# A change to a kernel

A Trainium2 kernel in raw Bass. Each change is traced through the code before it is run; then its result is given, and at the end why.

## The inputs

From the reference program:

~~~python
D_MODEL = 1024
BATCH = 1
SEQ = 512
DEPTH = 2
DEC_BATCH = 8
DEC_SEQ = 8
PAST_LEN = 4096
PAGE_SIZE = 128
N_META = 16
N_MIXERS = 2
SC_WIDTH = 3
CF_WIDTH = 31
D_SC = D_MODEL
D_CF = D_MODEL
N_GROUPS = 4
EXPERTS_PER_GROUP = 8
N_EXPERTS = N_GROUPS * EXPERTS_PER_GROUP
TOP_K = 2
D_EXPERT = D_MODEL // 4
ALPHA = float((2 * DEPTH) ** 0.25)
BETA = float((8 * DEPTH) ** -0.25)
N_A = (DEPTH + 1) // 2
N_B = DEPTH // 2
LN_EPS = 1e-5
kernel_name = "hybrid_shortconv_conformer_hmoe_step"
_drawn_inputs = setup_inputs
def setup_inputs(seed: int = 0) -> dict:
    key = jax.random.key(seed)
    ks = jax.random.split(key, 32)
    f32 = jnp.float32
    nrm = lambda k, shape, s: jax.random.normal(k, shape, f32) * s
    d, F = D_MODEL, D_EXPERT
    return {
        "x_prompt": nrm(ks[0], (BATCH, SEQ, d), 1.0),
        "x_sample": nrm(ks[1], (DEC_BATCH, DEC_SEQ, d), 1.0),
        "state_conv_a": nrm(ks[2], (N_A, DEC_BATCH, SC_WIDTH - 1, D_SC), 1.0),
        "state_conv_b": nrm(ks[3], (N_B, DEC_BATCH, CF_WIDTH - 1, D_CF), 1.0),
        "meta_tokens": nrm(ks[4], (N_META, d), 1.0),
        "sc_w_in": nrm(ks[5], (N_A, d, 3 * D_SC), d ** -0.5),
        "sc_conv_w": nrm(ks[6], (N_A, SC_WIDTH, D_SC), SC_WIDTH ** -0.5),
        "sc_w_out": nrm(ks[7], (N_A, D_SC, d), BETA * D_SC ** -0.5),
        "cf_w_pw1": nrm(ks[8], (N_B, d, 2 * D_CF), d ** -0.5),
        "cf_b_pw1": nrm(ks[9], (N_B, 2 * D_CF), 0.02),
        "cf_conv_w": nrm(ks[10], (N_B, CF_WIDTH, D_CF), CF_WIDTH ** -0.5),
        "cf_conv_b": nrm(ks[11], (N_B, D_CF), 0.02),
        "cf_ln_g": 1.0 + nrm(ks[12], (N_B, D_CF), 0.02),
        "cf_ln_b": nrm(ks[13], (N_B, D_CF), 0.02),
        "cf_w_pw2": nrm(ks[14], (N_B, D_CF, d), BETA * D_CF ** -0.5),
        "cf_b_pw2": nrm(ks[15], (N_B, d), 0.02),
        "ln1_g": 1.0 + nrm(ks[16], (DEPTH, d), 0.02),
        "ln1_b": nrm(ks[17], (DEPTH, d), 0.02),
        "ln2_g": 1.0 + nrm(ks[18], (DEPTH, d), 0.02),
        "ln2_b": nrm(ks[19], (DEPTH, d), 0.02),
        "rt_group_w": nrm(ks[20], (DEPTH, d, N_GROUPS), d ** -0.5),
        "rt_group_b": nrm(ks[21], (DEPTH, N_GROUPS), 0.01),
        "rt_expert_w": nrm(ks[22], (DEPTH, d, N_EXPERTS), d ** -0.5),
        "rt_expert_b": nrm(ks[23], (DEPTH, N_EXPERTS), 0.01),
        "moe_w_gate": nrm(ks[24], (DEPTH, N_EXPERTS, d, F), d ** -0.5),
        "moe_w_up": nrm(ks[25], (DEPTH, N_EXPERTS, d, F), d ** -0.5),
        "moe_w_down": nrm(ks[26], (DEPTH, N_EXPERTS, F, d), BETA * F ** -0.5),
    }
def setup_inputs(seed=0):
    import zlib
    import numpy as np
    out = dict(_drawn_inputs(seed))
    spreads = {}
    factors = {'cf_conv_b': 5.497,
     'cf_ln_g': 17.641,
     'cf_ln_b': 37.373,
     'cf_b_pw2': 16.217,
     'rt_group_b': 114.414,
     'rt_expert_b': 6.693}
    for name, (base, spread) in spreads.items():
        noise = np.random.default_rng([zlib.crc32(name.encode()), seed]).standard_normal(out[name].shape)
        drawn = base * np.exp(spread * noise) if base else spread * noise
        out[name] = __import__('jax').numpy.asarray(drawn.astype(out[name].dtype))
    for name, factor in factors.items():
        out[name] = (out[name] * factor).astype(out[name].dtype)
    return out
~~~

## The kernel

This version passes the check below. Parts that the changes do not touch are left out, as marked.

~~~python
from contextlib import ExitStack
import concourse.bass as bass
from concourse import mybir
ALU = mybir.AluOpType
ACT = mybir.ActivationFunctionType
F32 = mybir.dt.float32
F32R = mybir.dt.float32r
I32 = mybir.dt.int32
U32 = mybir.dt.uint32
BF16 = mybir.dt.bfloat16
AX = mybir.AxisListType.X
P = 128
# ... lines 13 to 15 left out
def build_decoder_step(nc, x_prompt, x_sample, state_a, state_b, meta, sc_w_in, sc_conv_w, sc_w_out,
# ... lines 17 to 19 left out
    _, SEQ, D = x_prompt.shape
    NS, DS, _ = x_sample.shape
    META = meta.shape[0]
    DEPTH, E, _, F = w_gate.shape
    G = rg_w.shape[2]
    EG = E // G
    KA, KB = sc_conv_w.shape[1], cf_conv_w.shape[1]
    HA, HB = KA - 1, KB - 1
    NP = META + SEQ
    T = NP + NS * DS
    NT = -(-T // P)
    ROWS = [min(P, T - t * P) for t in range(NT)]
    C = D // P
# ... lines 33 to 42 left out
    R = P // 2
# ... lines 44 to 60 left out
    with ExitStack() as ctx:
        def sb(name, shape, dt=F32):
            return ctx.enter_context(nc.sbuf_tensor(name, shape, dt))
        def sem(name):
            return ctx.enter_context(nc.semaphore(name))
        ps = ctx.enter_context(nc.psum_tensor("ps", [P, 8, BANK], F32))
        B_TURN, B_RANK, B_LOGIT = 6, 4, 5
# ... lines 68 to 75 stand in the diff
        assert C * T + DIAGS * P + C * SB >= SLOT
        at = SHARED * SLOT
# ... lines 78 to 83 left out
        KC = C // 2
# ... lines 85 to 92 left out
        w_hi = rounded("w_hi", [P, 2, KC, P], 2 * C * T)
        w_lo = rounded("w_lo", [P, 2, KC, P], 2 * C * T + 2 * KC * P)
        work = arena[:, ARENA - WORK:ARENA]
# ... lines 96 to 102 stand in the diff
        ones16 = sb("ones16", [P, P], BF16)
        before16 = sb("before16", [P, P], BF16)
        pick16 = sb("pick16", [P, NT, E], BF16)
        ident = sb("ident", [P, P])
        keep_h = sb("keep_h", [P, P])
        ones = sb("ones", [P, P])
        eps = sb("eps", [P, 1])
# ... lines 110 to 115 stand in the diff
        r_goh = sb("r_goh", [P, NT, G])
        pick = sb("pick", [P, 2, NT, E])
        gates = sb("gates", [P, 2, NT])
# ... lines 119 to 140 left out
        mv = sb("mv", [P, NT, 2])
        sd = sb("sd", [P, NT, 2])
# ... lines 143 to 149 left out
        at = C * T
# ... lines 151 to 175 left out
        xT = work[:, D:2 * D].rearrange("p (k n) -> p k n", n=P)
# ... lines 177 to 180 left out
        at = 0
# ... lines 182 to 193 left out
        at = C * T
        gate_y = [[arena[:, at + (2 * t + c) * P:at + (1 + 2 * t + c) * P] for c in range(2)] for t in range(NT)]
        assert C * T + 2 * NT * P <= 2 * NCH * UNIT
# ... lines 197 to 202 stand in the diff
        r_over = work[:, 1536:1536 + E * CAP].rearrange("p (e i) -> p e i", i=CAP)
# ... lines 204 to 214 left out
        x_dram = nc.dram_tensor("x_rows_dram", (T, D), F32).ap()
        y_dram = nc.dram_tensor("y_rows_dram", (PAIRS, D), F32).ap()
        def sc_tap(k, j): return cvec[:, k * C + j:k * C + j + 1]
        def bias_a(j): return cvec[:, KA * C + j:KA * C + j + 1]
        def bias_g(j): return cvec[:, KA * C + C + j:KA * C + C + j + 1]
# ... lines 220 to 231 stand in the diff
        x_stored = sem("x_stored")
# ... lines 233 to 236 left out
        rows_act = sem("rows_act")
# ... lines 238 to 243 left out
        mixer_slots_used = sem("mixer_slots_used")
        h_turned = sem("h_turned")
        hT_act, hT_dve = sem("hT_act"), sem("hT_dve")
# ... lines 247 to 256 left out
        state_turned, state_act, state_out = sem("state_turned"), sem("state_act"), sem("state_out")
        proj_done, z_done = sem("proj_done"), sem("z_done")
# ... lines 259 to 261 left out
        ln_gained, ln_done = sem("ln_gained"), sem("ln_done")
        logits_done, logits_read = sem("logits_done"), sem("logits_read")
        exp_in, exp_out = sem("exp_in"), sem("exp_out")
# ... lines 265 to 267 left out
        step_s = sem("dve_step")
        pool_step = sem("pool_step")
        L = range(DEPTH)
# ... lines 271 to 286 left out
        NWIN, NWOUT = C // WIN_BLOCKS, 2
# ... lines 288 to 328 left out
        def record(engine, s, first=0, n=2):
# ... lines 330 to 335 left out
        def _(sp):
# ... lines 337 to 341 left out
            def mixer_pieces(layer, i):
                n = SEQ_MIX[layer] + i
                s = slot(n)
                if layer == 0 and i < NWIN:
                    w = WIN_BLOCKS * P
                    v = s[:, 0:C * 3 * w].rearrange("p (k g c) -> p k g c", k=C, g=3)
                    src = sc_w_in[0].rearrange("(p k) (g c) -> p k g c", k=C, g=3)
                    return [(v[:, :, to, :], src[:, :, g, i * w:(i + 1) * w]) for to, g in ((0, 1), (1, 2), (2, 0))]
                if layer == 1 and i < NPW:
                    nb = min(PW_BLOCKS, C - i * PW_BLOCKS)
                    v = s[:, 0:C * 2 * nb * P].rearrange("p (k g c) -> p k g c", k=C, g=2)
                    src = cf_w1[0].rearrange("(p k) (g c) -> p k g c", k=C, g=2)
                    c0 = i * PW_BLOCKS * P
                    return [(v[:, :, to, :], src[:, :, g, c0:c0 + nb * P]) for to, g in ((0, 1), (1, 0))]
                half = i - (NWIN if layer == 0 else NPW)
# ... lines 357 to 359 left out
            def load_expert(layer, r, number=None):
# ... lines 361 to 369 left out
                for dst, src in ((s[:, 0:u], w_gate[layer, e1].rearrange("e (p k) f -> p (e k f)", k=C)),
                                 (s[:, u:2 * u], w_up[layer, e1].rearrange("e (p k) f -> p (e k f)", k=C)),
                                 (s[:, 2 * u:3 * u], w_down[layer, e1].rearrange("e (p k) d -> p (e k d)", k=FK))):
                    sp.dma_start(dst, src, **cond).then_inc(slot_loaded[r % SLOTS], 16)
            def wait_copied(layer, upto):
                duos = (upto + 1) // 2
                sp.wait_ge(gu_ready[layer], NCH * duos + 1)
                sp.wait_ge(dn_ready[layer], FK * duos + 1)
            def pass_on(n):
                sp.wait_ge(slot_loaded[place(n)], given[place(n)])
# ... lines 380 to 387 stand in the diff
                sp.dma_start(lnp[:, 0, :], ln1_g[0].partition_broadcast(P)).then_inc(lnp_loaded, 16)
                sp.dma_start(lnp[:, 1, :], ln1_b[0].partition_broadcast(P)).then_inc(lnp_loaded, 16)
            for layer in L:
                if layer > 0:
                    sp.wait_ge(tab_ready, layer)
                for i in range(MIX_SLOTS[layer] + SLOTS):
# ... lines 394 to 397 left out
                    if place(n) == SHARED:
                        sp.wait_ge(mixer_slots_used, sum(MIX_SLOTS[:layer + 1]))
                    if m is not None and place(n) != SHARED:
# ... lines 401 to 404 left out
                        else:
                            used = sum(MIX_SLOTS[:layer]) + m - SEQ_MIX[layer] + 1
                            sp.wait_ge(mixer_slots_used, used)
                    if n == 1:
                        for t in range(NT):
                            sp.wait_ge(h_loaded[t], 16 if 0 < t < NT - 1 else 32)
# ... lines 411 to 418 left out
                sp.wait_ge(tab_ready, layer + 1)
                base = list(given)
                with sp.Fori(1, E // SLOTS) as g:
                    for r in range(SLOTS):
                        behind = (r - LAG) % SLOTS
                        sofar = g * 48 - 48 + base[behind] if r < LAG else g * 48 + base[behind]
                        sp.wait_ge(slot_loaded[behind], sofar)
                        sp.sem_inc(weights_ready, 1)
# ... lines 427 to 434 left out
            for t in range(NT):
                sp.wait_ge(ln_done, NT * (2 * DEPTH - 1) + t + 1)
# ... lines 437 to 439 left out
                sp.dma_start(y_prompt[0, r0:r0 + hi - lo, :], h[lo:hi, t, :]).then_inc(out_stored, 16)
                if t == NT - 1:
                    sp.dma_start(y_sample.rearrange("s t d -> (s t) d"), h[META:ROWS[t], t, :]).then_inc(out_stored, 16)
            sp.wait_ge(out_stored, 16 * (NT + 1))
        @block.scalar
        def _(act):
# ... lines 446 to 452 left out
            def load_ln_params(i):
                gp, bp = ((ln1_g, ln1_b), (ln2_g, ln2_b))[i % 2]
                act.dma_start(lnp[:, 0, :], gp[i // 2].partition_broadcast(P)).then_inc(lnp_loaded, 16)
                act.dma_start(lnp[:, 1, :], bp[i // 2].partition_broadcast(P)).then_inc(lnp_loaded, 16)
# ... lines 457 to 467 stand in the diff
                last.then_inc(hT_act, 1)
            def split_hi(p):
                act.wait_ge(weights_ready, p.n + 1)
                for c in range(2):
# ... lines 472 to 474 left out
                    nc.scalar.copy(w_hi[:, i % 2], raw_chunk(p, c)).then_inc(w_hi_ready, 1)
            def scale_h(t, signal):
                nc.scalar.mul(h[0:ROWS[t], t, :], h[0:ROWS[t], t, :], ALPHA).then_inc(signal, 1)
            def deviation(m):
                t, n = m % NT, ROWS[m % NT]
                act.wait_ge(var_ready, m + 1)
                nc.scalar.activation(sd[0:n, t, 0:1], mv[0:n, t, 1:2], ACT.Sqrt, bias=eps[0:n, 0:1]).then_inc(sd_ready, 1)
# ... lines 482 to 489 left out
            def experts(l):
                act.wait_ge(tab_ready, l + 1)
                last = last_duo(act)
                def copy_xT(s):
                    act.wait_ge(x_turned[l], s + 1)
                    nc.scalar.copy(xT_e.rearrange("p (b k) n -> p b (k n)", b=2),
                                   ps[:, B_TURN:B_TURN + 2, :]).then_inc(xT_ready[l], 1)
# ... lines 497 to 527 left out
            for p in PRODUCTS[0]:
                split_hi(p)
                if p.index == 1:
                    act.wait_ge(rows_turned, 1)
                    nc.scalar.copy(cvec[:], ps[:, B_ROWS, 0:NV + KB * C])
                    nc.scalar.copy(hist_a[:].rearrange("p c n -> p (c n)"),
                                   ps[:, B_ROWS + 1, 0:C * NS * HA]).then_inc(rows_act, 1)
# ... lines 535 to 543 left out
                nc.scalar.copy(c_sb[j % 2].rearrange("p (a n) -> p a n", a=2),
                               ps[:, pair:pair + 2, 0:HALF]).then_inc(c_copied, 1)
            state_rows(0, SA)
            act.dma_start(new_a_prompt[0, 0], stage[0:HA, :]).then_inc(state_out, 16)
# ... lines 548 to 578 stand in the diff
                act.wait_ge(ln_done, (i + 2) * NT)
                load_ln_params(i + 2)
# ... lines 581 to 598 left out
                def keep_state(j, new):
                    u = glu_of[j]
                    nc.scalar.copy(keep[:, j, 0:HB], u[:, NP:WB])
                    nc.scalar.copy(keep[:, j, HB:SB].rearrange("p (s r) -> p s r", r=DS), new).then_inc(keep_b, 1)
# ... lines 603 to 661 left out
                act.dma_start(new_b_sample[0, :, HB - DS:HB, :], stage[HB:SB, :]).then_inc(state_out, 16)
# ... lines 663 to 667 left out
            act.wait_ge(state_out, 16 * 5)
        @block.gpsimd
        def _(pool):
            done = [0]
            def step(ins):
                done[0] += 1
                ins.then_inc(pool_step, 1)
                pool.wait_ge(pool_step, done[0])
# ... lines 676 to 692 left out
            for v in (sc_conv_w[0].rearrange("k (j c) -> (k j) c", c=P),
# ... lines 694 to 700 stand in the diff
            taps = cf_conv_w[0].rearrange("k (j c) -> (k j) c", c=P)
            for i in range(2):
                pool.dma_start(cfrows[i], taps[i * KBR:(i + 1) * KBR, :]).then_inc(rows_loaded, 16)
            pool.dma_start(harows, state_a[0].rearrange("s r d -> (s r) d")).then_inc(rows_loaded, 16)
            step(nc.gpsimd.iota(ids[:].bitcast(I32), pattern=[[1, 2], [2 * P, NT]], base=1, channel_multiplier=2))
            step(nc.gpsimd.tensor_copy(ids[:], ids[:].bitcast(I32)))
            for c in range(2):
                nc.gpsimd.tensor_tensor(ids[:, c], ids[:, c], valid[:], ALU.mult).then_inc(iota_made, 1)
            def split_lo(p):
# ... lines 710 to 714 left out
                if p.frees:
                    pool.wait_ge(w_lo_ready, i + 1)
                    pool.sem_inc(mixer_slots_used, 1)
            def experts(l):
# ... lines 719 to 731 left out
                pool.wait_ge(x_stored, 16 * NT * (l + 1))
# ... lines 733 to 738 left out
                with pool.Fori(0, last - 1) as s:
                    pool.wait_ge(x_turned[l], s + 2)
                    load_x(s + 2)
# ... lines 742 to 747 stand in the diff
                                                ALU.mult).then_inc(gates_laid, 1)
                store_y(last)
            pool.wait_ge(consts_made, 1)
            nc.gpsimd.tensor_scalar(keep_h[:], ident[:], ALPHA, None, ALU.mult).then_inc(alpha_laid, 1)
            for layer in L:
                if layer == 1:
                    pool.wait_ge(b2_loaded, 16)
                    for t in range(NT):
                        n = ROWS[t]
                        pool.wait_ge(h_mul, t + 1)
                        nc.gpsimd.tensor_tensor(h[0:n, t, :], h[0:n, t, :], stage[0:n, :], ALU.add).then_inc(h_scaled, 1)
# ... lines 759 to 763 left out
        def _(pe):
            pe.wait_ge(consts_made, 3)
            pe.wait_ge(zeros_made, 1)
            def turn_h(m):
                t, n = m % NT, ROWS[m % NT]
# ... lines 769 to 775 stand in the diff
                last.then_inc(h_turned, 1)
            def product_T(p, pair, done):
# ... lines 778 to 793 left out
                pe.sem_inc(w_used, 1)
            def product_plain(p, pair, done):
# ... lines 796 to 801 left out
                last.then_inc(done, 1)
# ... lines 803 to 847 stand in the diff
                    pe.wait_ge(ln_gained, NT * (2 * layer + 1) + t - 2)
                for half in range(2):
                    nc.tensor.matmul(ps[0:n, bank + half, :], keep_h[0:n, 0:n], h[0:n, t, half * DH:(half + 1) * DH],
                                     start=True, stop=False)
            def combine(layer, t):
                n, bank = ROWS[t], z_bank(t)
# ... lines 854 to 861 left out
            def combine_all(layer):
# ... lines 863 to 867 left out
                for t in range(NT):
                    if t >= 3:
                        alpha_h(layer, t)
# ... lines 871 to 880 stand in the diff
                    for u in range(t + 1):
# ... lines 882 to 888 left out
                pe.wait_ge(z_done, 2 * NT * (layer + 1))
# ... lines 890 to 899 left out
            def experts(l):
# ... lines 901 to 909 left out
                def gate_up(s, first):
# ... lines 911 to 913 left out
                    for c in range(NCH):
                        pe.wait_ge(gu_ready[l], NCH * s + (c + 2))
                        for i in range(2):
                            k = 2 * c + i
                            for x in range(2):
                                own = slice(x * R, (x + 1) * R)
# ... lines 920 to 923 left out
                def down(s, first):
# ... lines 925 to 927 left out
                    for k in range(FK):
                        pe.wait_ge(dn_ready[l], FK * s + (k + 2))
                        for half in range(2):
                            for x in range(2):
                                own = slice(x * R, (x + 1) * R)
# ... lines 933 to 942 left out
                pe.wait_ge(z_done, 2 * NT * (l + 1))
                pe.sem_inc(dn_used[l], 1)
# ... lines 945 to 957 left out
            for t in range(NT):
                pe.wait_ge(h_loaded[t], 16 if 0 < t < NT - 1 else 32)
                turn_h(t)
# ... lines 961 to 967 stand in the diff
                for j in range(C):
                    n = NS * HA
                    last = nc.tensor.transpose(ps[:, B_ROWS + 1, j * n:(j + 1) * n], harows[:, j * P:(j + 1) * P], ident[0:n, 0:n])
                last.then_inc(rows_turned, 1)
            for p in PRODUCTS[0]:
# ... lines 973 to 975 left out
                if p.index == 3:
                    pe.wait_ge(rows_act, 1)
# ... lines 978 to 981 left out
            for j in range(C):
                last = nc.tensor.transpose(ps[0:SA, 4 + j // 4, (j % 4) * P:(j % 4 + 1) * P], keep[:, j, 0:SA], ident[:])
            last.then_inc(state_turned, 1)
            pe.wait_ge(a_mixed, C)
            mixer_tail(0)
# ... lines 987 to 993 stand in the diff
                    pe.wait_ge(hist_read, i)
                for j in range(C):
                    last = nc.tensor.transpose(ps[:, 6 + j // 4, (j % 4) * NHB:(j % 4 + 1) * NHB],
                                               hb_rows[:, j * P:(j + 1) * P], ident[0:NHB, 0:NHB])
                last.then_inc(hist_turned, 1)
            def conv_taps(k0, k1):
# ... lines 1000 to 1013 left out
                if k1 == KB:
                    pe.wait_ge(diag_used, KB)
                    pe.sem_inc(pe_conv_done, 1)
# ... lines 1017 to 1057 left out
        def _(dve):
            done = [0]
            def step(ins):
                done[0] += 1
                ins.then_inc(step_s, 1)
                dve.wait_ge(step_s, done[0])
            nc.vector.memset(ones[:], 1.0)
            nc.vector.memset(ones16[:], 1.0)
            nc.vector.memset(eps[:], LN_EPS)
            nc.vector.memset(logit[:], 0.0)
            nc.vector.memset(scan[:], 0.0)
            nc.vector.memset(tab[:], 0)
# ... lines 1070 to 1080 stand in the diff
                    at = (slice(None), slice(i * KC, (i + 1) * KC), slice(t * P, t * P + n))
                    last = nc.vector.tensor_tensor(hT_lo[at], src, hT_hi[at].bitcast(F32), ALU.subtract)
                last.then_inc(hT_dve, 1)
            def aggregate(m):
                t, n = m % NT, ROWS[m % NT]
                nc.vector.bn_aggr(mv[0:n, t, :], bn[0:n, t].rearrange("p a b -> p (a b)")).then_inc(var_ready, 1)
            def ln_stats(m, halves):
                t, n = m % NT, ROWS[m % NT]
                for i in range(2):
# ... lines 1090 to 1117 stand in the diff
                    for half in range(2):
                        i = 2 * NT * layer + 2 * t + half
                        dve.wait_ge(proj_done, i + 1)
                        x = h[0:n, t, half * DH:(half + 1) * DH]
                        nc.vector.tensor_tensor(x, ps[0:n, 2 * (t % 2) + half, :], x, ALU.add).then_inc(z_done, 1)
# ... lines 1123 to 1135 stand in the diff
            def cut_ids():
                dve.wait_ge(iota_made, 9)
# ... lines 1138 to 1143 left out
            def route(layer):
                dve.wait_ge(logits_read, NT * (layer + 1))
# ... lines 1146 to 1148 left out
                gmax, gi, gsum, gp, m1, i1, m2, i2, dm, ex, den, w1 = small[0:12]
# ... lines 1150 to 1152 left out
                tt = nc.vector.tensor_tensor
                step(nc.vector.tensor_reduce(gmax, gl, AX, ALU.max))
                tt(r_g[:, 0], gl, over(gmax, G), ALU.subtract).then_inc(exp_in, 1)
# ... lines 1156 to 1164 left out
                for src, m, i, oh in ((sel, m1, i1, oh0), (sel2, m2, i2, oh1)):
# ... lines 1166 to 1170 left out
                    if src is sel:
                        step(nc.vector.scalar_tensor_tensor(out=sel2, in0=oh, scalar=-3.0e38, in1=sel,
                                                            op0=ALU.mult, op1=ALU.add))
                tt(dm, m2, m1, ALU.subtract).then_inc(exp_in, 1)
                step(tt(r_goh[:], r_goh[:], over(valid[:], G), ALU.mult))
                for c, oh in ((0, oh0), (1, oh1)):
                    ins = tt(pick[:, c].rearrange("p t (g e) -> p t g e", g=G),
                             r_goh[:].unsqueeze(3).to_broadcast([P, NT, G, EG]),
# ... lines 1179 to 1191 stand in the diff
                nc.vector.memset(cnt[:, 2, 0:EARLY], 1.0)
                nc.vector.tensor_scalar(cnt[:, 2, EARLY:E], cnt[:, 0, EARLY:E], 0.0, None, ALU.is_gt)
                step(tt(r_over, cnt[:, 0, :].unsqueeze(2).to_broadcast([P, E, CAP]),
                        steps[:].unsqueeze(1).to_broadcast([P, E, CAP]), ALU.is_gt))
                step(nc.vector.tensor_reduce(cnt[:, 1, :], r_over, AX, ALU.add))
                step(nc.vector.tensor_copy(scan[:, 0, :, H:], cnt[:, 1:3]))
                src, by = 0, 1
                while by < E:
                    step(tt(scan[:, 1 - src, :, H:], scan[:, src, :, H:], scan[:, src, :, H - by:H + E - by], ALU.add))
                    src, by = 1 - src, 2 * by
# ... lines 1202 to 1219 left out
                tt(r_low[:], iota_n[:].unsqueeze(1).to_broadcast([P, 2 * NT, P]),
                   poshf[:, 0].unsqueeze(2).to_broadcast([P, 2 * NT, P]), ALU.is_equal).then_inc(places_ready, 1)
# ... lines 1222 to 1243 left out
                step(nc.vector.tensor_reduce(duos, begun, AX, ALU.add))
                for i in range(2):
                    nc.vector.tensor_scalar(tab[:, T_LAST + i:T_LAST + i + 1], duos, float(i + 1), None, ALU.subtract)
                dve.wait_ge(cols_turned, layer + 1)
# ... lines 1248 to 1253 stand in the diff
                def copy_gu(s, ranks, first):
# ... lines 1255 to 1265 left out
                def multiply(s, first):
# ... lines 1267 to 1269 left out
                    nc.vector.tensor_tensor(hid, silu_sb, ps[:, B_GU, F:2 * F], ALU.mult).then_inc(hid_done[l], 1)
# ... lines 1271 to 1273 left out
                dve.sem_inc(gu_ready[l], 1)
# ... lines 1275 to 1288 left out
            def combine(layer):
                for t in range(NT):
                    m = NT * (2 * layer + 1) + t
                    dve.wait_ge(combined, NT * layer + t + 1)
                    halves = ps[0:ROWS[t], z_bank(t):z_bank(t) + 2, :]
# ... lines 1294 to 1297 left out
            dve.wait_ge(rows_act, 1)
            for i in range(2):
                step(nc.vector.memset(u_in[i][:, 0:HA], 0.0))
            for j in range(C):
# ... lines 1302 to 1323 left out
                nc.vector.tensor_tensor(m[:, 0:HALF], ps[:, pair, 0:HALF], acc_a[:, 0:HALF], ALU.mult)
                nc.vector.tensor_tensor(m[:, HALF:NP], ps[:, pair + 1, 0:PH], acc_a[:, HALF:NP], ALU.mult)
                sampled = work[:, 2 * LA + 2 * T + WA:2 * LA + 2 * T + LA]
                ins = nc.vector.tensor_tensor(seqs(m[:, NP:T], DS), seqs(ps[:, pair + 1, PH:HALF], DS),
# ... lines 1328 to 1333 stand in the diff
            combine(0)
# ... lines 1335 to 1339 left out
            def gate(j):
# ... lines 1341 to 1350 left out
                for out, in0, in1 in (
                        (u[:, HB:HB + HALF], ps[:, pair, 0:HALF], sg[:, 0:HALF]),
                        (u[:, HB + HALF:WB], ps[:, pair + 1, 0:PH], sg[:, HALF:NP]),
                        (new, seqs(ps[:, pair + 1, PH:HALF], DS), seqs(sg[:, NP:T], DS))):
# ... lines 1355 to 1360 stand in the diff
                sums = (seqs(mixT[:, j, :], DS), seqs(odd_taps, DS))
                dve.wait_ge(spread, DVE_CONVS.index(j) + 1)
                for k in range(KB):
# ... lines 1364 to 1366 left out
                    out, src = sums[k % 2], v[:, :, k:k + DS]
# ... lines 1368 to 1379 left out
                nc.vector.tensor_tensor(mixT[:, j, :], mixT[:, j, :], odd_taps, ALU.add).then_inc(conv_step, 1)
                taken += 1
                dve.wait_ge(conv_step, taken)
                dve.sem_inc(conv_done, 1)
            dve.wait_ge(pe_conv_read, 1)
            dve.wait_ge(sums_done, 1)
            for a, own in enumerate(halves_of):
                nc.vector.tensor_scalar(mean_sb[:, own], ps[:, B_SUM + a, 0:HALF], 1.0 / D, None, ALU.mult).then_inc(centred, 1)
            dve.wait_ge(vars_done, 1)
            for a, own in enumerate(halves_of):
                dve.wait_ge(mean_squared, a + 1)
                nc.vector.scalar_tensor_tensor(out=rstd_sb[:, own], in0=ps[:, B_VAR + a, 0:HALF], scalar=1.0 / D,
                                               in1=odd_taps[:, own], op0=ALU.mult, op1=ALU.subtract).then_inc(centred, 1)
# ... lines 1393 to 1430 left out
~~~

## The check

Each version is built for the chip and then run in the instruction-level simulator with its race detector on. The run must end, and the outputs must be finite and agree with the reference within bounds. A version can fail by a data race, a semaphore race, a deadlock, NaN or inf, wrong values, a read of memory that it has not written, or a refusal by the build. The simulator fills memory that was never written with NaN and refuses most reads of bytes that still belong to an earlier tile.

## Change 1, to the kernel above

~~~diff
--- before.py
+++ after.py
@@ -68,8 +68,6 @@
         B_GU, B_HIDT, B_Y = 0, 1, 2
         def turn_bank(m):
             return B_TURN - 2 * (m % 4) if m < NT else B_TURN
-        def turned_by_dve(m):
-            return m if m <= 2 * NT else max(2 * NT, m - NT)
         B_ROWS = 6
         DIAGS = 8
         ring = sb("ring", [P, SHARED * SLOT + C * T + DIAGS * P + C * SB])
@@ -96,7 +94,7 @@
         stage = sb("stage", [P, D])
         lnp = sb("lnp", [P, 2, D])
         hist_a = sb("hist_a", [P, C, NS * HA])
-        NV = KA * C + 2 * C + 3 * C
+        NV = KA * C + 2 * C + 3 * C + 2 * DEPTH * C
         cvec = sb("cvec", [P, NV + KB * C])
         rw = sb("rw", [P, DEPTH, C, G + E])
         rb = sb("rb", [P, DEPTH, G + E])
@@ -110,6 +108,7 @@
         iota_p = sb("iota_p", [P, 2])
         iota_m = sb("iota_m", [P, EG])
         valid = sb("valid", [P, NT])
+        fold = sb("fold", [P, DEPTH, 2, G + E])
         logit = sb("logit", [P, NT, G + E])
         r_small = sb("r_small", [P, 24, NT])
         r_g = sb("r_g", [P, 3, NT, G])
@@ -197,6 +196,7 @@
         def z_bank(t):
             return (4, 0, 2)[t % 3]
         assert len(picked) == NT and C * T + DIAGS * P + C * SB >= 6 * D
+        rb_k = pick[:].rearrange("p c t e -> p (c t e)")[:, 0:C * (G + E)].rearrange("p (k g) -> p k g", k=C)
         r_e = work[:, 0:6 * NT * EG].rearrange("p (i t e) -> p i t e", t=NT, e=EG)
         r_pick = work[:, 512:512 + NT * E].rearrange("p (t e) -> p t e", e=E)
         r_pos = work[:, 1024:1024 + 2 * NT * E].rearrange("p (i t e) -> p i t e", t=NT, e=E)
@@ -220,12 +220,16 @@
         def conv_b(j): return cvec[:, KA * C + 2 * C + j:KA * C + 2 * C + j + 1]
         def cln_g(j): return cvec[:, KA * C + 3 * C + j:KA * C + 3 * C + j + 1]
         def cln_b(j): return cvec[:, KA * C + 4 * C + j:KA * C + 4 * C + j + 1]
+        def ln1_col(l, i): return cvec[:, KA * C + (5 + 2 * l + i) * C:KA * C + (6 + 2 * l + i) * C]
         def cf_tap(k, j): return cvec[:, NV + k * C + j:NV + k * C + j + 1]
         h_turn = h[:].rearrange("p t (q k) -> p t k q", k=C)
         def seqs(ap, width):
             return ap.rearrange("p (s w) -> p s w", w=width)
         h_loaded = [sem(f"h_loaded{t}") for t in range(NT)]
         rows_loaded = sem("rows_loaded")
+        gates_made = sem("gates_made")
+        fold_in, fold_done, fold_read = sem("fold_in"), sem("fold_done"), sem("fold_read")
+        z_turned, zT_ready = sem("z_turned"), sem("zT_ready")
         router_loaded = sem("router_loaded")
         lnp_loaded = sem("lnp_loaded")
         b2_loaded = sem("b2_loaded")
@@ -380,8 +384,8 @@
                 sp.sem_inc(weights_ready, 1)
             def load_router():
                 for l in L:
-                    sp.dma_start(rw[:, l, :, 0:G], rg_w[l].rearrange("(p k) g -> p k g", k=C)).then_inc(router_loaded, 16)
-                    sp.dma_start(rw[:, l, :, G:G + E], re_w[l].rearrange("(p k) e -> p k e", k=C)).then_inc(router_loaded, 16)
+                    sp.dma_start(rw[:, l, :, 0:G], rg_w[l].rearrange("(k p) g -> p k g", k=C)).then_inc(router_loaded, 16)
+                    sp.dma_start(rw[:, l, :, G:G + E], re_w[l].rearrange("(k p) e -> p k e", k=C)).then_inc(router_loaded, 16)
                     sp.dma_start(rb[:, l, 0:G], rg_b[l].partition_broadcast(P)).then_inc(router_loaded, 16)
                     sp.dma_start(rb[:, l, G:G + E], re_b[l].partition_broadcast(P)).then_inc(router_loaded, 16)
                 sp.dma_start(new_b_sample[0, :, 0:HB - DS, :], state_b[0, :, DS:HB, :]).then_inc(state_out, 16)
@@ -457,11 +461,9 @@
             def copy_hT(m):
                 t, n = m % NT, ROWS[m % NT]
                 act.wait_ge(h_turned, m + 1)
-                for i in range(1 if m // NT % 2 else 2):
+                for i in range(2):
                     src = ps[:, turn_bank(m) + i, :].rearrange("p (k n) -> p k n", n=P)[:, :, 0:n]
-                    if m // NT % 2:
-                        last = nc.scalar.copy(xT[:, 0:KC, 0:n], src)
-                    elif m >= NT:
+                    if m >= NT:
                         last = nc.scalar.copy(hT[:, i * KC:(i + 1) * KC, t * P:t * P + n], src)
                     else:
                         last = nc.scalar.copy(hT_hi[:, i * KC:(i + 1) * KC, t * P:t * P + n], src)
@@ -548,31 +550,39 @@
             act.dma_start(new_a_sample[0].rearrange("s r d -> (s r) d"), stage[HA:SA, :]).then_inc(state_out, 16)
             for layer in L:
                 i = 2 * layer
-                for t in range(NT + 1):
+                def copy_zT(t, half):
+                    n = ROWS[t]
+                    act.wait_ge(z_turned, 2 * NT * layer + 2 * t + half + 1)
+                    src = ps[:, B_TURN + half, :].rearrange("p (k n) -> p k n", n=P)[:, :, 0:n]
+                    nc.scalar.copy(xT[:, half * KC:(half + 1) * KC, 0:n], src).then_inc(zT_ready, 1)
+                def store_x(t):
+                    n = ROWS[t]
+                    act.wait_ge(ln_done, i * NT + t + 1)
+                    act.dma_start(x_dram[t * P:t * P + n, :], h[0:n, t, :]).then_inc(x_stored, 16)
+                for t in range(NT):
                     if t >= 1:
-                        act.wait_ge(ln_done, i * NT + t)
-                        n = ROWS[t - 1]
-                        act.dma_start(x_dram[(t - 1) * P:(t - 1) * P + n, :], h[0:n, t - 1, :]).then_inc(x_stored, 16)
-                        copy_hT((i + 1) * NT + t - 1)
-                    if t < NT:
-                        deviation(i * NT + t)
-                act.wait_ge(ln_done, (i + 1) * NT)
-                load_ln_params(i + 1)
-                if layer == 0:
-                    act.wait_ge(state_out, 16 * 3)
-                    act.dma_start(stage[:], cf_b2[0].partition_broadcast(P)).then_inc(b2_loaded, 16)
+                        copy_zT(t - 1, 1)
+                        store_x(t - 1)
+                    copy_zT(t, 0)
+                    deviation(i * NT + t)
+                copy_zT(NT - 1, 1)
                 for r in range(2):
                     act.wait_ge(exp_in, 2 * layer + r + 1)
                     if r == 0:
                         nc.scalar.activation(r_g[:, 2], r_g[:, 0], ACT.Exp).then_inc(exp_out, 1)
                     else:
                         nc.scalar.activation(r_small[:, 9], r_small[:, 8], ACT.Exp).then_inc(exp_out, 1)
+                store_x(NT - 1)
+                load_ln_params(i + 1)
+                if layer == 0:
+                    act.wait_ge(state_out, 16 * 3)
+                    act.dma_start(stage[:], cf_b2[0].partition_broadcast(P)).then_inc(b2_loaded, 16)
                 experts(layer)
                 for t in range(NT + 1):
                     if t < NT:
                         deviation((i + 1) * NT + t)
                     if layer == 0 and t >= 1:
-                        copy_hT((i + 2) * NT + t - 1)
+                        copy_hT(NT + t - 1)
                         scale_h(t - 1, h_mul)
                 if layer == DEPTH - 1:
                     continue
@@ -694,7 +704,8 @@
                       cf_b1[0:1].rearrange("o (j c) -> (o j) c", c=P),
                       cf_conv_b[0:1].rearrange("o (j c) -> (o j) c", c=P),
                       cf_ln_g[0:1].rearrange("o (j c) -> (o j) c", c=P),
-                      cf_ln_b[0:1].rearrange("o (j c) -> (o j) c", c=P)):
+                      cf_ln_b[0:1].rearrange("o (j c) -> (o j) c", c=P),
+                      *(v[l:l + 1].rearrange("o (j c) -> (o j) c", c=P) for l in L for v in (ln1_g, ln1_b))):
                 n = v.shape[0]
                 pool.dma_start(vrows[at:at + n, :], v).then_inc(rows_loaded, 16)
                 at += n
@@ -742,6 +753,7 @@
                     store_y(s)
                 store_y(last - 1)
                 pool.wait_ge(products_over, l + 1)
+                pool.wait_ge(gates_made, l + 1)
                 for t in range(NT):
                     for c in range(2):
                         nc.gpsimd.tensor_scalar(gate_y[t][c], ident[:], gates[:, c, t:t + 1], None,
@@ -769,7 +781,7 @@
                 before = m - 3 if m < NT else m
                 if before >= 1:
                     pe.wait_ge(hT_act, before)
-                    pe.wait_ge(hT_dve, turned_by_dve(before))
+                    pe.wait_ge(hT_dve, min(before, NT))
                 for k in range(C):
                     last = nc.tensor.transpose(ps[:, turn_bank(m) + k // 4, (k % 4) * P:(k % 4) * P + n],
                                                h_turn[0:n, t, k, :], ident[0:n, 0:n])
@@ -803,45 +815,64 @@
                 if p.frees:
                     pe.wait_ge(done, p.index + 1)
                     pe.sem_inc(mixer_slots_used, 1)
-            def project(layer, t, half):
+            def project(layer, t, half, js):
                 n = ROWS[t]
                 n0 = SEQ_MIX[layer] + MIX_SLOTS[layer] - 2
                 w = slot(n0 + half)[:, 0:C * DH].rearrange("p (j n) -> p j n", j=C)
                 pe.wait_ge(weights_ready, n0 + half + 1)
                 if layer == 1:
                     pe.wait_ge(b_mixed, C if t * P + n <= HALF else 2 * C)
-                for j in range(C):
+                for j in js:
                     last = nc.tensor.matmul(ps[0:n, 2 * (t % 2) + half, :], mixT[:, j, t * P:t * P + n],
                                             w[:, j, :], start=(j == 0), stop=(j == C - 1))
-                last.then_inc(proj_done, 1)
-            def route(layer, t):
+                if j == C - 1:
+                    last.then_inc(proj_done, 1)
+            def turn_z(layer, t, half):
                 n = ROWS[t]
-                m = NT * (2 * layer + 1) + t
-                pe.wait_ge(hT_act, m + 1)
-                pe.wait_ge(hT_dve, turned_by_dve(m + 1))
+                pe.wait_ge(z_done, 2 * NT * layer + 2 * t + half + 1)
+                if half == 0 and t == 0:
+                    pe.wait_ge(fold_read, layer + 1)
+                if t >= 1:
+                    pe.wait_ge(zT_ready, 2 * NT * layer + 2 * (t - 1) + half + 1)
+                for k in range(KC):
+                    at = (half * KC + k) * P
+                    last = nc.tensor.transpose(ps[:, B_TURN + half, k * P:k * P + n], h[0:n, t, at:at + P], ident[0:n, 0:n])
+                last.then_inc(z_turned, 1)
+            def route(layer, t, half):
+                n = ROWS[t]
+                pe.wait_ge(zT_ready, 2 * NT * layer + 2 * t + half + 1)
+                if half == 0 and t >= 1:
+                    pe.wait_ge(logits_read, NT * layer + t)
                 w = G + E
-                for k in range(C):
+                for k in range(half * KC, (half + 1) * KC):
                     last = nc.tensor.matmul(ps[0:n, B_LOGIT, t * w:(t + 1) * w], xT[:, k, 0:n],
                                             rw[:, layer, k, :], start=(k == 0), stop=(k == C - 1))
-                last.then_inc(logits_done, 1)
+                if half == 1:
+                    last.then_inc(logits_done, 1)
+            def fold_norm(layer):
+                pe.wait_ge(fold_in, layer + 1)
+                nc.tensor.matmul(ps[:, B_TURN, 0:C * (G + E)], ones[:], rb_k.rearrange("p k g -> p (k g)"), start=True, stop=True)
+                nc.tensor.matmul(ps[:, B_TURN + 1, 0:C * (G + E)], ones[:], rw[:, layer].rearrange("p k g -> p (k g)"),
+                                 start=True, stop=True).then_inc(fold_done, 1)
             def mixer_tail(layer):
-                def turn(t):
-                    pe.wait_ge(ln_done, NT * 2 * layer + t + 1)
-                    turn_h(NT * (2 * layer + 1) + t)
+                fold_norm(layer)
                 for t in range(NT):
                     if t >= 2:
                         pe.wait_ge(z_done, 2 * NT * layer + 2 * (t - 1))
-                    project(layer, t, 0)
+                    project(layer, t, 0, range(C))
                     if t >= 1:
-                        turn(t - 1)
-                    project(layer, t, 1)
-                    if t == NT - 1:
-                        pe.wait_ge(proj_done, 2 * NT * (layer + 1))
-                        pe.sem_inc(mixer_slots_used, 2)
+                        turn_z(layer, t - 1, 1)
+                    project(layer, t, 1, range(KC))
                     if t >= 1:
-                        route(layer, t - 1)
-                turn(NT - 1)
-                route(layer, NT - 1)
+                        route(layer, t - 1, 0)
+                        route(layer, t - 1, 1)
+                    turn_z(layer, t, 0)
+                    project(layer, t, 1, range(KC, C))
+                pe.wait_ge(proj_done, 2 * NT * (layer + 1))
+                pe.sem_inc(mixer_slots_used, 2)
+                route(layer, NT - 1, 0)
+                turn_z(layer, NT - 1, 1)
+                route(layer, NT - 1, 1)
             def alpha_h(layer, t):
                 n, bank = ROWS[t], z_bank(t)
                 if t >= 3:
@@ -871,10 +902,10 @@
                     combine(layer, t)
                     if layer == 0 and t >= 1:
                         pe.wait_ge(ln_done, NT + t)
-                        turn_h(2 * NT + t - 1)
+                        turn_h(NT + t - 1)
                 if layer == 0:
                     pe.wait_ge(ln_done, NT + NT)
-                    turn_h(3 * NT - 1)
+                    turn_h(2 * NT - 1)
             def rank(layer):
                 pe.wait_ge(picks_ready, layer + 1)
                 for t in range(NT):
@@ -961,7 +992,7 @@
             pe.wait_ge(hT_act, NT)
             pe.wait_ge(hT_dve, NT)
             def turn_rows():
-                pe.wait_ge(rows_loaded, 16 * 8)
+                pe.wait_ge(rows_loaded, 16 * (8 + 2 * DEPTH))
                 nc.tensor.transpose(ps[:, B_ROWS, 0:NV], vrows, ident[0:NV, 0:NV])
                 for i in range(2):
                     nc.tensor.transpose(ps[:, B_ROWS, NV + i * KBR:NV + (i + 1) * KBR], cfrows[i], ident[0:KBR, 0:KBR])
@@ -987,7 +1018,7 @@
             rank(0)
             experts(0)
             combine_all(0)
-            pe.wait_ge(hT_act, 3 * NT)
+            pe.wait_ge(hT_act, 2 * NT)
             def turn_history(i):
                 pe.wait_ge(hist_loaded, 16 * (i + 1))
                 if i:
@@ -1070,11 +1101,6 @@
             nc.vector.memset(stage[:], 0.0).then_inc(zeros_made, 1)
             def copy_hT(m):
                 t, n = m % NT, ROWS[m % NT]
-                if m // NT % 2:
-                    dve.wait_ge(h_turned, m + 1)
-                    src = ps[:, B_TURN + 1, :].rearrange("p (k n) -> p k n", n=P)[:, :, 0:n]
-                    nc.vector.tensor_copy(xT[:, KC:C, 0:n], src).then_inc(hT_dve, 1)
-                    return
                 dve.wait_ge(hT_act, m + 1)
                 for i in range(2):
                     src = ps[:, turn_bank(m) + i, :].rearrange("p (k n) -> p k n", n=P)[:, :, 0:n]
@@ -1090,28 +1116,55 @@
                     ins = nc.vector.bn_stats(bn[0:n, t, i, :], halves[:, i, :])
                 step(ins)
                 aggregate(m)
-            def ln_apply(m, halves):
+            def ln_gain(m, halves):
                 t, n = m % NT, ROWS[m % NT]
                 x = h[0:n, t, :].rearrange("p (a c) -> p a c", a=2)
-                gain, shift = [lnp[0:n, i, :].rearrange("p (a c) -> p a c", a=2) for i in range(2)]
+                gain = lnp[0:n, 0, :].rearrange("p (a c) -> p a c", a=2)
                 dve.wait_ge(var_ready, m + 1)
                 dve.wait_ge(lnp_loaded, 32 * (m // NT + 1))
                 nc.vector.scalar_tensor_tensor(out=x, in0=halves, scalar=mv[0:n, t, 0:1], in1=gain,
                                                op0=ALU.subtract, op1=ALU.mult).then_inc(ln_gained, 1)
+            def ln_rstd(m):
+                t, n = m % NT, ROWS[m % NT]
                 dve.wait_ge(sd_ready, m + 1)
                 step(nc.vector.reciprocal(sd[0:n, t, 1:2], sd[0:n, t, 0:1]))
+            def ln_shift(m):
+                t, n = m % NT, ROWS[m % NT]
+                x = h[0:n, t, :].rearrange("p (a c) -> p a c", a=2)
+                shift = lnp[0:n, 1, :].rearrange("p (a c) -> p a c", a=2)
                 dve.wait_ge(ln_gained, m + 1)
                 nc.vector.scalar_tensor_tensor(out=x, in0=x, scalar=sd[0:n, t, 1:2], in1=shift,
                                                op0=ALU.mult, op1=ALU.add).then_inc(ln_done, 1)
+            def ln_apply(m, halves):
+                ln_gain(m, halves)
+                ln_rstd(m)
+                ln_shift(m)
             def read_logits(layer, t):
                 n, w = ROWS[t], G + E
+                own = logit[0:n, t, :]
                 dve.wait_ge(logits_done, NT * layer + t + 1)
+                step(nc.vector.scalar_tensor_tensor(out=own, in0=fold[0:n, layer, 1, :], scalar=mv[0:n, t, 0:1],
+                                                    in1=ps[0:n, B_LOGIT, t * w:(t + 1) * w], op0=ALU.mult, op1=ALU.add))
+                nc.vector.scalar_tensor_tensor(out=own, in0=own, scalar=sd[0:n, t, 1:2], in1=fold[0:n, layer, 0, :],
+                                               op0=ALU.mult, op1=ALU.add).then_inc(logits_read, 1)
+            def lay_fold(layer):
                 dve.wait_ge(router_loaded, 16 * 4 * DEPTH)
-                nc.vector.tensor_tensor(logit[0:n, t, :], ps[0:n, B_LOGIT, t * w:(t + 1) * w],
-                                        rb[0:n, layer, :], ALU.add).then_inc(logits_read, 1)
+                dve.wait_ge(rows_act, 1)
+                gain, shift = [ln1_col(layer, i).unsqueeze(2).to_broadcast([P, C, G + E]) for i in range(2)]
+                step(nc.vector.tensor_tensor(rb_k, rw[:, layer], shift, ALU.mult))
+                nc.vector.tensor_tensor(rw[:, layer], rw[:, layer], gain, ALU.mult).then_inc(fold_in, 1)
+            def read_fold(layer):
+                dve.wait_ge(fold_done, layer + 1)
+                for i in range(2):
+                    src = ps[:, B_TURN + i, 0:C * (G + E)].rearrange("p (k g) -> p g k", k=C)
+                    step(nc.vector.tensor_reduce(fold[:, layer, i, :], src, AX, ALU.add))
+                nc.vector.tensor_scalar(fold[:, layer, 1, :], fold[:, layer, 1, :], -1.0, None, ALU.mult)
+                nc.vector.tensor_tensor(fold[:, layer, 0, :], fold[:, layer, 0, :], rb[:, layer, :], ALU.add).then_inc(fold_read, 1)
+                dve.wait_ge(fold_read, layer + 1)
             def mixer_tail(layer):
-                def turned(t):
-                    copy_hT(NT * (2 * layer + 1) + t)
+                def rows(t):
+                    return h[0:ROWS[t], t, :].rearrange("p (a c) -> p a c", a=2)
+                read_fold(layer)
                 for t in range(NT):
                     m, n = NT * 2 * layer + t, ROWS[t]
                     dve.wait_ge(h_scaled, NT * layer + t + 1)
@@ -1123,13 +1176,15 @@
                         dve.wait_ge(z_done, i + 1)
                         ins = nc.vector.bn_stats(bn[0:n, t, half, :], x)
                         if half == 0 and t >= 1:
-                            turned(t - 1)
+                            dve.wait_ge(z_turned, 2 * NT * layer + 2 * t)
+                            ln_gain(m - 1, rows(t - 1))
+                            ln_shift(m - 1)
+                            read_logits(layer, t - 1)
                     step(ins)
                     aggregate(m)
-                    ln_apply(m, h[0:n, t, :].rearrange("p (a c) -> p a c", a=2))
-                    if t >= 1:
-                        read_logits(layer, t - 1)
-                turned(NT - 1)
+                    ln_rstd(m)
+                dve.wait_ge(z_turned, 2 * NT * (layer + 1))
+                ln_gain(m, rows(NT - 1))
                 read_logits(layer, NT - 1)
             def over(ap, n):
                 return ap.unsqueeze(2).to_broadcast([P, NT, n])
@@ -1179,13 +1234,7 @@
                              oh.unsqueeze(2).to_broadcast([P, NT, G, EG]), ALU.mult)
                 step(ins)
                 tt(pick16[:], pick[:, 0], pick[:, 1], ALU.add).then_inc(picks_ready, 1)
-                dve.wait_ge(exp_out, 2 * layer + 2)
-                step(nc.vector.tensor_reduce(gsum, r_g[:, 2], AX, ALU.add))
-                step(nc.vector.reciprocal(gp, gsum))
-                step(nc.vector.tensor_scalar(den, ex, 1.0, None, ALU.add))
-                step(nc.vector.reciprocal(w1, den))
-                step(tt(gates[:, 0, :], gp, w1, ALU.mult))
-                step(tt(gates[:, 1, :], gates[:, 0, :], ex, ALU.mult))
+                ln_shift(NT * (2 * layer + 1) - 1)
                 dve.wait_ge(ranked, layer + 1)
                 H = E // 2
                 step(nc.vector.tensor_copy(cnt[:, 0, :], ps[:, B_RANK, NT * E:(NT + 1) * E]))
@@ -1248,6 +1297,13 @@
                 nc.vector.tensor_scalar(tab[:, 0:TAB], ps[0:1, B_LOGIT, 0:TAB], -1.0, None, ALU.add)
                 dve.wait_ge(ids_ready, layer + 1)
                 nc.vector.tensor_copy(tab[:, T_EXPERT:T_LAST], ps[0:1, B_LOGIT, TAB:COLS * TAB]).then_inc(tab_ready, 1)
+                dve.wait_ge(exp_out, 2 * layer + 2)
+                step(nc.vector.tensor_reduce(gsum, r_g[:, 2], AX, ALU.add))
+                step(nc.vector.reciprocal(gp, gsum))
+                step(nc.vector.tensor_scalar(den, ex, 1.0, None, ALU.add))
+                step(nc.vector.reciprocal(w1, den))
+                step(tt(gates[:, 0, :], gp, w1, ALU.mult))
+                tt(gates[:, 1, :], gates[:, 0, :], ex, ALU.mult).then_inc(gates_made, 1)
             def experts(l):
                 dve.wait_ge(tab_ready, l + 1)
                 last = last_duo(dve)
@@ -1328,6 +1384,7 @@
                                               seqs(sampled, HA + DS)[:, :, 0:DS], ALU.mult)
                 ins.then_inc(a_mixed, 1)
             cut_ids()
+            lay_fold(0)
             mixer_tail(0)
             route(0)
             experts(0)
@@ -1355,6 +1412,7 @@
                     ins = nc.vector.scalar_tensor_tensor(out=out, in0=in0, scalar=bias_a(j), in1=in1,
                                                          op0=ALU.add, op1=ALU.mult)
                 ins.then_inc(glu_done, 1)
+            lay_fold(1)
             gate(0)
             for j in DVE_CONVS:
                 v = window_of[j]
~~~

### Trace

1. Hunks in order.
 - `turned_by_dve` is removed.
 - `NV` grows by 2·DEPTH·C = 32.
 - `fold` [P,2,2,36] is added, and `rb_k` is laid over `pick`.
 - `ln1_col` and the semaphores `gates_made`, `fold_in`, `fold_done`, `fold_read`, `z_turned`, `zT_ready` are added.
 - The router weights are loaded as `(k p)`.
 - ACT `copy_hT` loses its xT case, and the ACT tail loop uses `copy_zT` and `store_x`.
 - Pool loads four more vectors and waits on `gates_made`.
 - PE gets `turn_z`, `fold_norm`, a split `project` and a split `route`. The m indices drop by NT.
 - `rows_loaded` becomes 16·(8+2·DEPTH), and the `hT_act` wait becomes 2·NT.
 - DVE `ln_apply` is split, `read_logits` takes the fold, `lay_fold` and `read_fold` are added, the last `ln_shift` moves into `route`, and the gates are computed after `tab_ready`.

2. Shapes. T = 16+512+64 = 592, NT = 5, ROWS = 128×4 and 80, C = 8, G+E = 36. `rb_k` needs 288 of the 320 floats in `pick`. The old NV is 24+16+24 = 64 and the new one is 96. The rows loaded are 24+16+8+8+8+4·8 = 96. The transposes fill 96+248 = 344 columns of bank 6, within 512. SBUF growth is 576+128 bytes.

3. Is the row count right? The list had five vectors, plus two `cfrows` and one `harows`, which makes 8. Four more make 12 = 8+2·DEPTH. The order is l0 g, l0 b, l1 g, l1 b. `ln1_col(l,i)` starts at 24+(5+2l+i)·8 = 64 for (0,0), which matches. Column k, partition p is channel k·128+p, the same layout as `(k p) g -> p k g`.

4. The algebra. `lay_fold` sets rb_k = W·shift and then W = W·gain. Multiplication by `ones` sums over p, and `tensor_reduce` over `p g k` sums over k. fold0 = Σshift·W + rb and fold1 = −Σgain·W. `read_logits` gives (raw + fold1·mean)·rstd + fold0, which is the router applied to the normalised row. `scalar=mv[...0:1]` is the mean and `sd[...1:2]` is the reciprocal. Only one operand is in PSUM, as the Trainium skill's PSUM page requires.

5. Writers before readers for the fold. DVE waits `router_loaded` 16·4·2 = 128 and `rows_act` 1 before touching `rw` and `cvec`. PE waits `fold_in`, which is attached to the last DVE write. `rb_k` is written before it with `step`. `route` later overwrites `pick` after `read_fold` waited `fold_done`. Could waiting earlier on `router_loaded` block SP? Before, DVE reached that wait at t=1. The only `mixer_slots_used` increment inside the tail comes after all projections, so the earlier wait asks for nothing that the tail used to supply. The position of the `load_router` call is left out.

6. PE, first trips. t=0: project(0,0) fills bank 0 and proj_done is 1. Half of project(0,1) goes to bank 1. `turn_z(0,0)` waits z_done 1 and fold_read 1, then z_turned is 1. The rest of project(0,1) gives proj_done 2. DVE adds half 0 on proj_done 1, so z_done 1 does not need the second half. ACT copies on z_turned 1, then `deviation(0)` waits var_ready 1, which needs proj_done 2. No circle.

7. t=1: project(1,0) gives proj_done 3. `turn_z(0,1)` waits z_done 2 and z_turned is 2. `route(0,0)` and `route(0,1)` wait zT_ready 1 and 2. ACT makes the second after `deviation(0)`. DVE adds half 0 of t=1 (z_done 3), waits z_turned 2, does `ln_gain(0)` and `ln_shift(0)` (ln_done 1), then waits logits_done 1. ACT `store_x(0)` waits ln_done 1, already reachable. `turn_z(1,0)` waits z_done 3 and zT_ready 1. DVE then waits proj_done 4, which PE gives after `turn_z(1,0)`. All move.

8. Middle and last. At t=2, `route(1,0)` waits logits_read 1, given by DVE at t=1. After the loop, `route(4,0)` waits zT_ready 9 and logits_read 4, and `turn_z(4,1)` waits z_done 10 and zT_ready 8. Then z_turned 10 releases ACT's last copy and DVE's last `ln_gain`, and `route(4,1)` waits zT_ready 10. It closes. Layer 1 adds 2·NT = 10 to each `z_done`, `z_turned` and `zT_ready` count, and NT = 5 to `logits_read`.

9. Is the single xT overwritten while PE reads it? `copy_zT(t,0)` waits for the turn issued after both `route(t-1)` parts. The Trainium skill's TensorE page says that matmuls complete in program order, so z_turned 2t+1 covers those reads. `copy_zT(t,1)` waits for a later turn still.

10. Banks. Projection bank reuse at t≥2 waits z_done 2(t−1), exactly the z adds of t−2. Turn banks 6 and 7 wait for zT_ready of the same half of t−1. Bank 5 writes wait for `logits_read`. The accumulations of `project` and `route` stay in different banks, so an interleaved start=True clears no open group's bits; the zero region is one bank.

11. `h`: `ln_gain(t-1)` waits z_turned 2t, both halves turned, before it overwrites z. The last `ln_shift` is in `route`. ACT serves both `exp_in` steps before `store_x(NT-1)`, so its ln_done wait cannot block the exponentials. `load_ln_params(i+1)` follows ln_done of the last tile, so the shift row is still intact. PE `alpha_h` comes after experts, which hang on `tab_ready` and on x rows that pool loads after `x_stored`.

12. hT counts. m is 0..4 and then 5..9. `h_turned` and `hT_act` reach 10, and hT_dve stays at 5 = min(before, NT). `turn_h(5)` waits hT_act 5. The wait 2·NT matches the loop's last copy.

13. Gates. They are computed after `tab_ready` from `r_g[:,2]` and `ex`, and pool waits `gates_made` l+1. Whether a left-out line reuses those small slots cannot be read. r_small has 24 slots and these names take 12.

14. Fold write in banks 6 and 7. Layer 0: PE has waited `a_mixed` C and `fold_in`, which DVE gives after its last pair reads. Layer 1: `lay_fold(1)` runs before `gate(0)`, so fold_in 2 is old by `mixer_tail(1)`, and `b_mixed` is waited only in `project`, after `fold_norm`. Does DVE still read `B_VAR` there? If B_VAR or B_SUM were 6, a missing wait would let PE overwrite the read. The values of `B_SUM` and `B_VAR` and PE's lines just before are left out, so nothing printed convicts it.

15. `read_fold` leaves the negation without its own wait. The Trainium skill says VectorE's queue is strict FIFO but that its drain does not order a same-engine read after a write. `fold_read` is attached to the following instruction and waited, and an intervening op stands between.

16. Weighing. Counts, banks, algebra and buffer reuse close. The riskiest new access is `fold_norm(1)` writing banks 6 and 7: its `fold_in` wait orders the operands, not earlier PSUM readers. For layer 0, `pe.wait_ge(a_mixed, C)` closes it; for layer 1 it rests on left-out lines, and a fault there would be a race. The printed lines favour a pass.

Verdict before the run: it passes the check (chance of passing: 64 in 100).

### Result

The version passed the check.

## Why change 1 passed

A near version failed with a data race:

~~~text
PsumBankConflict: PSUM bank conflict (core 0): PE WRITE(ps) and the earlier DVE READ(ps) both use PSUM bank 5, partitions 0-31, and nothing orders them: the earlier instruction is DVE instruction #166 and engine PE is only synchronized with DVE instructions through #165.
[cut]
~~~

From that version to this one:

~~~diff
--- before.py
+++ after.py
@@ -842,4 +842,6 @@
                 n = ROWS[t]
                 pe.wait_ge(zT_ready, 2 * NT * layer + 2 * t + half + 1)
+                if half == 0 and t >= 1:
+                    pe.wait_ge(logits_read, NT * layer + t)
                 w = G + E
                 for k in range(half * KC, (half + 1) * KC):
~~~

The tightest place is bank 5. `route(layer, t, 0)` opens a matmul group there while DVE's `read_logits` of tile t−1 may still read other columns of it. The Trainium skill's PSUM page says that two engines must not touch one bank and quadrant together, whatever the columns.

`zT_ready` gives part of the order. On ACT, `store_x(t-1)` waits `ln_done` before `copy_zT(t, 0)`, so PE learns that `ln_shift` of tile t−1 is over. The PSUM read comes just after it on DVE. That fits the message: synchronized through #165, with the bank 5 read as #166.

For t = 1 to 3, `turn_z(t, 1)` has already waited `z_done` 2t+2 (layer 0), which DVE signals after that read and its `step`. For t = 4 the code issues `route(layer, NT - 1, 0)` before `turn_z(layer, NT - 1, 1)`. PE then has only `z_done` 9, signalled before the read. The unordered pair is thus likely `route(4,0)` against `read_logits(3)`; the message names only bank, engines and numbers.

`pe.wait_ge(logits_read, NT * layer + t)` waits for 4 here (9 in layer 1). Its increment sits on the instruction after the stepped read. DVE can reach it, since from PE it needs only `proj_done` 9, `z_turned` 8 and `logits_done` 4, all issued before this wait.

On a chip. No chip run of this version is shown, and a pass in the simulator leaves that open.

The trace in hindsight. Step 10 names the deciding wait, and step 8 counts `logits_read` 4 for `route(4,0)`. Neither says that the last tile alone lacks another ordering path: the reordered end of `mixer_tail` was not examined for it. 

Step 16 put the main risk at `fold_norm(1)` on banks 6 and 7. The run reported no conflict there, which settles step 14's doubt for the simulator only. Steps 13 and 14, and the `load_router` position in step 5, rested on left-out lines. The pass settles them in the simulator as well.

To carry over. When matmuls are reordered around a PSUM bank that another engine reads, follow for the last trip, outside the loop's pattern, which wait covers the previous tile's read. Judge by bank and quadrant, not by columns.
